# A change to a kernel

A Trainium2 kernel in Tile. Each change is traced through the code before it is run; then its result is given, and at the end why.

## The inputs

From the reference program:

~~~python
D_MODEL = 1024
BATCH = 1
SEQ = 256
DEPTH = 2
N_MIXERS = 2
EPS = 1e-6
BLOCK = 128
RET_HEADS = D_MODEL // 256
RET_DK = 256
RET_DV = 2 * RET_DK
RET_QK = RET_HEADS * RET_DK
RET_V = RET_HEADS * RET_DV
RET_IN = 2 * RET_QK + 2 * RET_V
ROPE_BASE = 10000.0
SB_HEADS = D_MODEL // 64
SB_DH = 64
SB_IN = 3 * SB_HEADS * SB_DH
D_FF = 2816
CONV_W = 3
DEPTH_2 = 1
D_MIX = D_MODEL
D_MLSTM = D_MIX // 2
D_MOBA = D_MIX - D_MLSTM
MLSTM_HEADS = 4
MLSTM_HEAD_DIM = D_MLSTM // MLSTM_HEADS
MLSTM_CHUNK = 64
CONV_WIDTH = 4
MOBA_HEADS = 8
MOBA_HEAD_DIM = D_MOBA // MOBA_HEADS
MOBA_BLOCK = 256
MOBA_TOPK = 3
MOBA_Q_CHUNK = 32
N_GROUPS = 4
EXPERTS_PER_GROUP = 8
N_EXPERTS = N_GROUPS * EXPERTS_PER_GROUP
EXPERT_TOPK = 2
D_EXPERT = 512
MOE_ROW_BLOCK = 256
IN_COLS = 4 * D_MLSTM + 2 * MLSTM_HEADS + 3 * D_MOBA
_drawn_inputs = setup_inputs
def setup_inputs(seed=0):
    out = dict(first_inputs(seed))
    for name, value in second_inputs(seed + 1).items():
        if name != "x":
            out[name + "_2"] = value
    return out
def setup_inputs(seed=0):
    import zlib
    import numpy as np
    out = dict(_drawn_inputs(seed))
    spreads = {}
    factors = {'sb_norm': 3.939,
     'b_ada_2': 3.206,
     'g_norm1_2': 8.0,
     'b_conv_2': 128.002,
     'g_mlstm_head_2': 8.0,
     'g_norm2_2': 4.693,
     'b_router_group_2': 64.0,
     'b_router_expert_2': 8.0,
     'g_final_2': 20.82}
    for name, (base, spread) in spreads.items():
        noise = np.random.default_rng([zlib.crc32(name.encode()), seed]).standard_normal(out[name].shape)
        drawn = base * np.exp(spread * noise) if base else spread * noise
        out[name] = __import__('jax').numpy.asarray(drawn.astype(out[name].dtype))
    for name, factor in factors.items():
        out[name] = (out[name] * factor).astype(out[name].dtype)
    return out
~~~

## The kernel

This version passes the check below. Parts that the changes do not touch are left out, as marked.

~~~python
import collections
import functools
from contextlib import ExitStack
import numpy as np
import concourse.bass as bass
import concourse.tile as tile
from concourse import mybir
F32 = mybir.dt.float32
F32R = mybir.dt.float32r
BF16 = mybir.dt.bfloat16
I32 = mybir.dt.int32
U32 = mybir.dt.uint32
# ... lines 13 to 15 left out
T = 256
NT = 2
D = 1024
KC = 8
EPS = 1e-6
RH = 4
FB = 22
E = 32
SL = 64
# ... lines 25 to 32 stand in the diff
        "exp": "exp_and_others"}
class Half:
    def __init__(self, st, i):
        self.st, self.i, self.q = st, i, {}
    def __getitem__(self, c):
# ... lines 38 to 41 left out
class Stream:
    def __init__(self, nc, ring, split, plan):
        self.nc, self.split, self.plan = nc, split, plan
        self.slots = [(ring, "ring", RING)] * RING
        self.at = 0
        self.nd = self.ns = self.ng = self.cur = 0
        self.raw, self.parts, self.free = {}, {}, RING
        self.done, self.tail, self.hold = set(), 0, False
        self.todo = collections.deque()
        self.quarters = [(c, h) for c, (_, _, s) in enumerate(plan) if s for h in range(4)]
        self.dve = set()
    def extend(self, pool, tag, n):
        k = (self.nd - self.at) % len(self.slots)
        self.slots = [(pool, tag, n)] * n + self.slots[k:] + self.slots[:k]
# ... lines 56 to 66 stand in the diff
            self.raw[self.nd] = t
            self.nd += 1
            self.free -= 1
    def release(self, c):
        self.raw.pop(c)
# ... lines 72 to 76 left out
    def ahead(self, n):
        while self.ns < len(self.quarters) and self.ns <= n:
# ... lines 79 to 81 left out
            src = self.raw[c][:, h * 512:h * 512 + 512]
            hi = self.split.tile([128, 512], F32R, tag="hi", name="hi", bufs=NSPLIT)
            lo = self.split.tile([128, 512], F32R, tag="lo", name="lo", bufs=NSPLIT)
# ... lines 85 to 109 left out
    def chunk(self, name):
# ... lines 111 to 113 left out
        assert self.plan[c][0] == name, (name, self.plan[c][0])
        self.cur += 1
        return c, self.raw[c]
class Body:
    COLS = {"big": 2048, "mid": 1024, "rot": 512, "row": 768, "nat": 1024, "gain": 1024, "k2": 512, "k1": 256,
            "kr": 388, "kz": 768}
    F32RS = {"big", "mid", "rot", "row"}
# ... lines 121 to 127 stand in the diff
        self.psa = None
        ctx.enter_context(tc.manual_schedule())
        self.banks("psa")
        ctx.callback(lambda: self.psa_ctx.__exit__(None, None, None))
        self.phase_ctx = None
# ... lines 133 to 140 stand in the diff
        def add(name, arr, idx=None, split=True):
            for i in (range(arr.shape[0]) if idx is None else idx):
                plan.append((name, arr[i], split))
        def ada(s, name, arr, n=8):
            add("ada", a["ada"][s], range(8 - n, 6), split=False)
            add(name, arr, [0])
            add("ada", a["ada"][s], range(6, 8), split=False)
# ... lines 148 to 186 left out
    def declare(self, pool, **bufs):
        for cls, n in bufs.items():
            self.bufs[cls] = (pool, n)
    def phase(self, name, **bufs):
        self.end_phase()
        self.phase_ctx = self.tc.tile_pool(name=name, bufs=1, side="left")
# ... lines 193 to 198 left out
    def view(self, cls, shape, name):
        pool, bufs = self.bufs[cls]
        t = pool.tile([128, self.COLS[cls]], F32R if cls in self.F32RS else F32, tag=cls, name=name, bufs=bufs)
        t = t[:, 0:int(np.prod(shape[1:]))]
        return t if len(shape) == 2 else t.rearrange("p (a b) -> p a b", a=shape[1])
    def pair(self, shape, cls, name):
        return [self.view(cls, shape, name + s) for s in "hl"]
    def small(self, name, n=2):
        return self.const.tile([128, n], F32, tag=f"sm{n}", name=name, bufs=16)
    def junk(self, n):
        return self.const.tile([128, 512], BF16, tag="junk", name="junk", bufs=1)[:, 0:n]
    def w(self, name="w"):
        return self.ps.tile([128, 512], F32, tag="w", name=name, bufs=4)
# ... lines 212 to 220 left out
    def load(self, name, shape, src, eng=None, pool=None):
        t = (pool or self.const).tile(shape, F32, name=name)
        (eng or self.nc.gpsimd).dma_start(out=t, in_=src)
        return t
    def gain(self, src):
        t = self.view("gain", [128, D], "gain")
        self.nc.gpsimd.dma_start(out=t, in_=src.partition_broadcast(128))
        return [t[:, 0:512], t[:, 512:]]
    def table(self, name):
        self.set = name
        self.nc.scalar.preload_act_table_set(SETS[name])
    def mm3(self, out, l, r, start, stop, **k):
        mm = self.nc.tensor.matmul
        mm(out, l[0], r[0], start=start, stop=False, **k)
        mm(out, l[0], r[1], start=False, stop=False, **k)
        mm(out, l[1], r[0], start=False, stop=stop, **k)
    def hilo(self, hi, lo, src):
        self.nc.scalar.activation(hi, src, AF.Copy)
        self.nc.vector.tensor_tensor(lo, src, hi.bitcast(F32), op=ALU.subtract)
    def transpose4(self, src, c0, name="tr", p=None):
        p = self.w(name) if p is None else p
        for j in range(4):
            self.nc.tensor.transpose(p[:, j * 128:j * 128 + 128], src[:, c0 + j * 128:c0 + j * 128 + 128], self.ident)
        return p
    def natural(self, name, xT, evac, mid=None):
        out = [self.w("nat_ps") for _ in range(NT)]
        for g in range(4):
# ... lines 248 to 250 left out
            for t in range(NT):
                for k in range(2):
                    kc = g * 2 + k
# ... lines 254 to 257 left out
    def transposed(self, name, xT, outs, split=False):
        if split:
            hs = [self.st.half(name) for _ in outs]
# ... lines 261 to 271 left out
    def rows(self, name, yT, accs, first, last, gate=None):
# ... lines 273 to 282 left out
        st = self.st
        hs = [st.half(name) for _ in yT]
        st.hold = True
        for i, hh in enumerate(hs):
            for h in range(2):
                part(0, i, h, hh)
        self.table(self.norm_set)
        for h in range(2):
            self.add_x(0, h, accs[0][h], gate)
            self.nh(0, h)
# ... lines 293 to 299 stand in the diff
                self.nb(0)
        self.na(1)
        st.hold = False
    def add_x(self, t, h, s, gate=None):
        nc = self.nc
        c = slice(h * 512, h * 512 + 512)
        if gate is not None:
            g = self.view("k2", [128, 512], "gx")
            nc.vector.tensor_tensor(g, s, gate[:, c], op=ALU.mult)
            s = g
        nc.vector.tensor_tensor(self.x[:, t, c], self.x[:, t, c], s, op=ALU.add)
        self.square(t, h)
    def square(self, t, h):
        if h == 0:
# ... lines 314 to 322 stand in the diff
            nc.vector.tensor_tensor(r[:, 0:1], ss[:, 0:1], ss[:, 1:2], op=ALU.add)
            return self.rsqrt(r[:, 0:1], D)
        nc.vector.tensor_scalar(r[:, 0:1], ss[:, 0:1], 1.0 / D, EPS, op0=ALU.mult, op1=ALU.add)
        if self.set == "ln":
            nc.scalar.activation(r[:, 1:2], ss[:, 1:2], AF.Ln, scale=1.0 / D, bias=r[:, 0:1])
# ... lines 328 to 334 stand in the diff
        c = s.shape[-1]
        h, y, u = [self.small(x)[:, 0:c] for x in "hyu"]
        V.tensor_scalar(h, s, 0.5 / n, 0.5 * EPS, op0=ALU.mult, op1=ALU.add)
        yi = y.bitcast(I32)
        V.tensor_scalar(yi, h.bitcast(I32), -0.5, float(0x5F3759DF - 0x00400000), op0=ALU.mult, op1=ALU.add)
        for _ in range(3):
            if eng is None:
# ... lines 342 to 360 left out
    def norm_b(self, t, y, xT):
        ps = [self.transpose4(y, h * 512, p=self.a("tr")) for h in range(2)]
# ... lines 363 to 365 left out
    def xT(self):
        return self.pair([128, KC, T], "big", "xT")
    def plain_norm(self):
        self.norm_set = "sqrt"
        y = {}
        def na(t):
            y[t] = self.norm_a(t, self.gain_next)
        def nb(t):
# ... lines 374 to 380 stand in the diff
        self.gate = more() if more else None
        self.st.ahead(self.st.ng + 1)
        self.nb(1)
        self.st.ahead(self.st.ng + 3)
        for _ in range(3):
            next(fill)
        self.fill = fill
        return self.nxT
    def filled(self):
        for _ in self.fill:
            pass
    def ada(self, s):
        nc = self.nc
        p = self.w("ada")
        for kc in range(KC):
            c, raw = self.st.chunk("ada")
            for g in range(4):
                nc.tensor.matmul(p[32 * g:32 * g + 32, 0:384], self.csil[:, kc:kc + 1].to_broadcast([128, 32]), raw[:, g * 384:g * 384 + 384],
                                 start=kc == 0, stop=kc == KC - 1)
            self.st.release(c)
            yield
        if s % 2:
            m = self.mod[:, s // 2, :]
        else:
            m = self.view("nat", [128, 384], "mod")
            nc.gpsimd.dma_start(out=m, in_=self.arr["bada"][:, s, :])
        nc.vector.tensor_tensor(m, m, p[:, 0:384], op=ALU.add)
        yield
        q = self.w("adaT")
        for j in range(3):
# ... lines 411 to 419 stand in the diff
            o = 0
            for g, lo, hi in parts:
                nc.tensor.matmul(r[:, o:o + hi - lo], self.sel[:, g, :], m[:, lo:hi], start=True, stop=True)
                o += hi - lo
            nc.scalar.activation(t[:, i * 512:i * 512 + 512], r, AF.Copy)
        return t
    def setup(self):
        nc, a = self.nc, self.arr
        V = nc.vector
# ... lines 429 to 436 left out
        zero, one = self.view("nat", [128, D], "zero"), self.const.tile([1, 128], F32, name="one")
# ... lines 438 to 442 left out
        self.gain_next = [self.a("gain") for _ in range(2)]
        for h in range(2):
            nc.tensor.matmul(self.gain_next[h], one, row[0:1, h * 512:h * 512 + 512], start=True, stop=True)
        self.ss = {}
# ... lines 447 to 460 left out
        for _ in range(n):
# ... lines 462 to 467 left out
        self.gain_next = self.gain(a["ffn_norm"][0])
# ... lines 469 to 478 left out
    def rotary(self, p):
        nc = self.nc
        src = p.rearrange("p (c t) -> p c t", c=2)
# ... lines 482 to 485 left out
        nc.vector.tensor_tensor(a, src, cos, op=ALU.mult)
        nc.vector.tensor_tensor(b, src, sin, op=ALU.mult)
# ... lines 488 to 596 left out
    def stick(self, xT):
# ... lines 598 to 603 left out
        mm = functools.partial(nc.tensor.matmul, skip_group_check=True)
        C3 = lambda t: t.rearrange("p (e c) -> p e c", e=2)
        st = {}
# ... lines 607 to 659 left out
        def av(p, o=None):
            o = self.w("av") if o is None else o
            aT, v = st.pop(("a", p)), st.pop(("v", p))
            for e in range(2):
                A = [z[:, e * 384:e * 384 + 384] for z in aT]
# ... lines 665 to 697 left out
    def affine(self, out, p, h, A, B):
        for j in range(4):
            k = h * 4 + j
            i = p[:, j * 128:j * 128 + 128]
            if h:
                self.nc.scalar.activation(out[:, j, :], i, AF.Identity, scale=A[:, k:k + 1], bias=B[:, k:k + 1])
            else:
                self.nc.vector.tensor_scalar(out[:, j, :], i, A[:, k:k + 1], B[:, k:k + 1], op0=ALU.mult, op1=ALU.add)
    def affine_T(self, t, z, A, B, xT):
        nc = self.nc
        ps = [self.transpose4(z, h * 512, p=self.a("tr")) for h in range(2)]
# ... lines 709 to 713 left out
    def entry_norm(self):
        nc = self.nc
        self.norm_set = "sqrt"
        A = self.const.tile([128, KC], F32, name="A1")
        nc.vector.scalar_tensor_tensor(A, self.modc[:, 8:16], 1.0, self.gcol[:, 0, :], op0=ALU.add, op1=ALU.mult)
        B = self.modc[:, 0:8]
        zs, xs, rs, ss = {}, {}, {}, {}
        def nh(t, h):
# ... lines 722 to 727 left out
        def na(t):
# ... lines 729 to 734 left out
            for h in range(2):
                c = slice(h * 512, h * 512 + 512)
                nc.vector.tensor_scalar(z[:, c], xs[t][:, c], rr[:, 0:1], None, op0=ALU.mult)
        def nb(t):
            if t == 0:
                self.nxT = self.xT()
            self.affine_T(t, zs[t], A, B, self.nxT)
# ... lines 742 to 748 stand in the diff
        cml = self.load("cml", [128, 1414], a["cml"], pool=pp)
        ghead = self.load("ghead", [128, 512], a["ghead"].partition_broadcast(128), pool=pp)
        self.mixc = cml, ghead, wf
    def mixers(self, xT):
        nc, a = self.nc, self.arr
        mm = nc.tensor.matmul
# ... lines 755 to 757 left out
        M2, ones = cml[:, 1158:1286], cml[:, 1286:1414]
        wg = [pp.tile([128, KC, 8], F32R, name="wg" + x) for x in "hl"]
        self.hilo(wg[0], wg[1], wf)
        small, st = self.small, self.st
        gi = pp.tile([128, NT, 8], F32, name="gi")
        lf = pp.tile([128, NT, 4], F32, name="lf")
        S = {}
# ... lines 765 to 800 left out
        def qkm_post(h):
            u, s = S.pop(("u", h)), {}
            def silu():
# ... lines 804 to 933 left out
        def mo2(i, late=False):
            for e in range(2):
                sm, su = need("p", i, e)
# ... lines 937 to 964 left out
        def nat(name, evac):
# ... lines 966 to 1015 left out
        mo3(3)
        yt(2)
        yt(3)
        self.open_experts()
# ... lines 1020 to 1034 stand in the diff
        V = nc.vector
        self.norm_set = "sqrt"
# ... lines 1037 to 1126 stand in the diff
        V.tensor_copy(inc, nb)
# ... lines 1128 to 1156 stand in the diff
        for k in range(2):
            for t in range(NT):
                b = self.mp.tile([128, 128], F32, tag="bc", name="bc", bufs=2)
                nc.vector.tensor_copy(b, src[:, t, k:k + 1].to_broadcast([128, 128]))
# ... lines 1161 to 1187 stand in the diff
        p = self.w("gu")
        for kc in range(KC):
            raw, done = chunks(kc)
            for i in range(2):
# ... lines 1192 to 1198 stand in the diff
    def h_T(self, h):
        nc = self.nc
        p = self.w("hT")
# ... lines 1202 to 1208 stand in the diff
        nc = self.nc
        p = self.w("y")
        for c in range(4):
            raw, done = chunks(c)
            for i in range(2):
                h = i ^ odd
                nc.tensor.matmul(p[64 * i:64 * i + 64, :], hT[:, c, :], raw[:, h * 512:h * 512 + 512],
                                 start=c == 0, stop=c == 3)
            done()
        return p
    def scatter_rows(self, idx, rows, wts, name):
# ... lines 1220 to 1270 stand in the diff
                    now[0] = st.chunk(name)
                    return now[0][1][:, 0:D], lambda: None
                i, raw = now[0]
# ... lines 1274 to 1320 stand in the diff
                self.add_x(t, h, accs[t][h], gate2)
# ... lines 1322 to 1328 stand in the diff
        nc, a = self.nc, self.arr
        xT = self.setup()
        self.table("silu")
        fill = self.ada(0)
        self.retention(xT, fill)
        if self.upto == 1:
            return self.dump()
        xT = self.boundary(fill, 4)
        self.table("silu")
        self.gain_next = self.gain(a["sb_norm"][0])
# ... lines 1339 to 1343 left out
        xT = self.boundary(self.ada(1))
        self.table("ln")
        self.gain_next = self.gain(a["ffn_norm"][1])
# ... lines 1347 to 1350 left out
        self.conv = self.load("conv", [128, 2 * FB, 4], a["conv"][:, 1], pool=self.pp)
        xT = self.boundary(self.ada(2))
        self.table("silu")
        self.gain_next = self.gain(a["final_norm"])
        self.entry_norm()
        self.ffn(1, xT)
        if self.upto == 4:
# ... lines 1358 to 1364 stand in the diff
            return self.dump()
        self.experts()
    def dump(self):
        self.end_phase()
        self.nc.sync.dma_start(out=self.arr["out"].rearrange("(t p) d -> p t d", p=128), in_=self.x)
# ... lines 1370 to 1373 left out
def _lay(inputs):
# ... lines 1375 to 1429 left out
    o["gcol"] = c(np.stack([g("g_norm1_2")[0], g("g_norm2_2")[0]]).reshape(2, 8, 128).transpose(2, 0, 1))
    o["g_final"] = c(g("g_final_2"))
    o["gu"] = np.stack([g("w_expert_gate_2")[0].reshape(E, 4, 2, 128, 512),
                        g("w_expert_up_2")[0].reshape(E, 4, 2, 128, 512)], 3).transpose(0, 1, 4, 2, 3, 5)
    o["gu"] = c(o["gu"].reshape(E, 4, 128, 2048))
    o["dn"] = c(g("w_expert_down_2")[0].reshape(E, 2, 2, 128, 1024).transpose(0, 1, 3, 2, 4).reshape(E, 2, 128, 2048))
# ... lines 1436 to 1447 stand in the diff
        i > j, one, full, i > j, one,
        i == j, zero, none, i == j, zero,
        NEG * (i < j), zero, none, NEG * (i < j), zero,
        i <= j, full], 1).astype(f)
    o["ident"] = np.eye(128, dtype=f)
    pos = np.arange(T, dtype=np.float64)
# ... lines 1454 to 1456 left out
    lg = np.log(1.0 - 2.0 ** (-5.0 - np.arange(RH)))
# ... lines 1458 to 1461 left out
        for kt, (off, q0) in enumerate(((0, 0), (256, 128))):
# ... lines 1463 to 1480 left out
~~~

## The check

Each version is built for the chip and then run in the instruction-level simulator with its race detector on. The run must end, and the outputs must be finite and agree with the reference within bounds. A version can fail by a data race, a semaphore race, a deadlock, NaN or inf, wrong values, a read of memory that it has not written, or a refusal by the build. The simulator fills memory that was never written with NaN and refuses most reads of bytes that still belong to an earlier tile. Tile gives a tile its slot at its first write; tiles of one tag take their slots in the order in which the code first writes them, while other ready work may be reordered; a deadlock over slots is found when the kernel is built.

## Change 1, to the kernel above

~~~diff
--- before.py
+++ after.py
@@ -25,8 +25,9 @@
 XB = 7
 NEG = -1.0e30
 RING = 8
-RING2 = 1
-RING3 = 5
+RING2 = 3
+RING3 = 6
+FAR = 4096.0
 NSPLIT = 8
 AHEAD = 6
 SETS = {"sqrt": "sqrt_and_others", "silu": "silu_and_others", "ln": "natural_log_exp_and_others",
@@ -56,11 +57,19 @@
         self.at = self.nd
         self.free += n
         self.fill()
+    def buffer(self):
+        pool, tag, n = self.slots[(self.nd - self.at) % len(self.slots)]
+        return pool.tile([128, 2048], F32, tag=tag, name=tag, bufs=n)
+    def spare(self):
+        assert self.nd >= len(self.plan) and self.free > 0
+        t = self.buffer()
+        self.nd += 1
+        self.free -= 1
+        return t
     def fill(self):
         while self.nd < len(self.plan) and self.free > 0:
-            pool, tag, n = self.slots[(self.nd - self.at) % len(self.slots)]
             src = self.plan[self.nd][1]
-            t = pool.tile([128, 2048], F32, tag=tag, name=tag, bufs=n)
+            t = self.buffer()
             w = src.shape[-1] // (4 if self.nd < 2 else 1)
             for o in range(0, src.shape[-1], w):
                 self.nc.sync.dma_start(out=t[:, o:o + w], in_=src[:, o:o + w])
@@ -121,7 +130,7 @@
     def __init__(self, ctx, tc, a, upto=99):
         self.tc, self.nc, self.arr, self.ctx, self.upto = tc, tc.nc, a, ctx, upto
         pool = lambda name, **k: ctx.enter_context(tc.tile_pool(name=name, bufs=1, **k))
-        self.bufs = {}
+        self.bufs, self.route_tiles = {}, {}
         self.const = pool("const", side="left")
         ringp = pool("ringp", side="left")
         self.ps = pool("ps", space=PSUM)
@@ -133,8 +142,10 @@
         self.right = ExitStack()
         ctx.push(self.right)
         self.xp = self.right.enter_context(tc.tile_pool(name="xp", bufs=1, side="right"))
-        self.declare(self.const, nat=3, gain=1)
+        self.declare(self.const, gain=1)
         self.declare(self.xp, big=2)
+        self.natp_ctx = tc.tile_pool(name="natp", bufs=1, side="left")
+        self.declare(self.natp_ctx.__enter__(), nat=3)
         self.st = Stream(self.nc, ringp, self.xp, self.plan())
     def plan(self):
         a, plan = self.arr, []
@@ -293,7 +304,11 @@
         self.na(0)
         for h in range(2):
             for i, hh in enumerate(hs):
+                if h and i == len(hs) // 2:
+                    self.nm(0)
                 part(1, i, h, hh)
+            if h:
+                self.nl(1)
             self.add_x(1, h, accs[1][h], gate)
             self.nh(1, h)
             if not h:
@@ -314,9 +329,9 @@
             self.ss[t] = self.small("ss")
         self.nc.scalar.activation(self.junk(512), self.x[:, t, h * 512:h * 512 + 512], AF.Square,
                                   accum_out=self.ss[t][:, h:h + 1])
-    def rstd_x(self, t):
-        return self.rstd(self.ss[t])
-    def rstd(self, ss):
+    def rstd_x(self, t, out=None):
+        return self.rstd(self.ss[t], out)
+    def rstd(self, ss, out=None):
         nc = self.nc
         r = self.small("rs")
         if self.set == "exp":
@@ -328,7 +343,9 @@
             nc.scalar.activation(r[:, 1:2], r[:, 1:2], AF.Exp, scale=-0.5)
         else:
             nc.scalar.activation(r[:, 1:2], ss[:, 1:2], AF.Sqrt, scale=1.0 / D, bias=r[:, 0:1])
-            nc.vector.reciprocal(r[:, 1:2], r[:, 1:2])
+            out = r[:, 1:2] if out is None else out
+            nc.vector.reciprocal(out, r[:, 1:2])
+            return out
         return r[:, 1:2]
     def rsqrt(self, s, n, sign=False, eng=None):
         V = eng or self.nc.vector
@@ -374,7 +391,10 @@
             if t == 0:
                 self.nxT = self.xT()
             self.norm_b(t, y[t], self.nxT)
-        self.nh, self.na, self.nb = lambda t, h: None, na, nb
+        self.hooks(na, nb)
+    def hooks(self, na, nb, nh=None, nm=None, nl=None):
+        none = lambda *a: None
+        self.nh, self.na, self.nb, self.nm, self.nl = nh or none, na, nb, nm or none, nl or none
     def boundary(self, fill, n=8, more=None):
         for _ in range(n - 2):
             next(fill)
@@ -411,9 +431,8 @@
             nc.tensor.transpose(q[:, j * 128:j * 128 + 128], m[:, j * 128:j * 128 + 128], self.ident)
         nc.vector.tensor_copy(self.modc[:, s * 12:s * 12 + 12].rearrange("p (g j) -> p g j", g=4),
                               q[:, 0:384].rearrange("p (j g r) -> p g j r", j=3, r=32)[:, :, :, 0])
-    def spread(self, s, cls):
-        nc = self.nc
-        t = self.view(cls, [128, D], "gate")
+    def spread(self, s, t):
+        nc = self.nc
         m = self.mod[:, s // 2, :]
         for i, parts in enumerate((((1, 128, 384), (2, 0, 256)), ((2, 256, 384), (3, 0, 384)))):
             r = self.w("gate")
@@ -742,7 +761,7 @@
             for h in range(2):
                 c = slice(h * 512, h * 512 + 512)
                 nc.gpsimd.tensor_scalar(self.x[:, t, c], xs[t][:, c], rs[t], None, op0=ALU.mult)
-        self.nh, self.na, self.nb = nh, na, nb
+        self.hooks(na, nb, nh)
     def mix_consts(self):
         a, pp = self.arr, self.pp
         wf = self.load("wgf", [128, KC, 8], a["w_gates"], pool=pp)
@@ -1020,15 +1039,19 @@
         self.router_norm()
         self.rows("mix", [[z[:, j, :] for z in yT] for j in range(4, 8)], accs, False, True, gate=self.gate)
     def open_experts(self):
-        a = self.arr
+        nc, a = self.nc, self.arr
         self.end_phase()
+        self.natp_ctx.__exit__(None, None, None)
         mp = self.mp = self.ctx.enter_context(self.tc.tile_pool(name="mp", bufs=1, side="left"))
         self.declare(mp, k2=2)
-        tt = self.tt = {}
-        for n, shape in (("wr", [128, KC, 36]), ("br", [128, 36]), ("iota", [128, T]), ("lt", [128, 128]),
-                         ("on", [128, 128]), ("pidx", [128, 36])):
-            src = a[n].partition_broadcast(128) if n == "br" else a[n]
-            tt[n] = self.load(n, shape, src, pool=mp)
+        rc = self.load("rc", [128, 482], a["rc"], pool=mp)
+        cols, o = {}, 0
+        for n, w in (("io", 129), ("first", 32), ("past", 32), ("slot", 32), ("xslot", 1), ("lt", 128), ("on", 128)):
+            cols[n] = rc[:, o:o + w]
+            o += w
+        self.rc = cols
+        self.wr = self.load("wr", [128, KC, 36], a["wr"], pool=mp)
+        self.br = self.load("br", [128, 36], a["br"].partition_broadcast(128), pool=mp)
         self.st.extend(mp, "ring2", RING2)
     def router_norm(self):
         nc = self.nc
@@ -1037,90 +1060,123 @@
         A = self.A2 = self.mp.tile([128, KC], F32, name="A2")
         V.scalar_tensor_tensor(A, self.modc[:, 32:40], 1.0, self.gcol[:, 1, :], op0=ALU.add, op1=ALU.mult)
         B = self.B2 = self.modc[:, 24:32]
-        z = self.z = [None, None]
-        hT = [self.mp.tile([128, 4, T], F32, tag="Y", name="hx", bufs=2) for _ in range(2)]
+        p = self.w("brp")
+        for kc in range(KC):
+            nc.tensor.matmul(p[:, 0:36], B[:, kc:kc + 1].to_broadcast([128, 128]), self.wr[:, kc, :],
+                             start=kc == 0, stop=kc == KC - 1)
+        V.tensor_tensor(self.br, self.br, p[:, 0:36], op=ALU.add)
+        V.tensor_tensor(self.wr, self.wr, A[:, :, None].to_broadcast([128, KC, 36]), op=ALU.mult)
+        self.rx = self.mp.tile([128, NT], F32, name="rx")
+        hT, ps = {}, {}
         def na(t):
-            r = self.rstd_x(t)
-            z[t] = self.view("nat", [128, D], "z2")
-            for h in range(2):
-                c = slice(h * 512, h * 512 + 512)
-                V.tensor_scalar(z[t][:, c], self.x[:, t, c], r, None, op0=ALU.mult)
+            if t == 0:
+                self.rstd_x(t, self.rx[:, t:t + 1])
+        def tr(t, h, act):
+            if h == 0:
+                hT[t] = self.mp.tile([128, KC, 128], F32, tag=("Y", "xgp")[t], name="hx", bufs=1)
+            p = self.transpose4(self.x[:, t, :], h * 512, p=self.w("tr"))
+            c = slice(h * 4, h * 4 + 4)
+            p = p.rearrange("p (j t) -> p j t", j=4)
+            if act:
+                nc.scalar.activation(hT[t][:, c, :], p, AF.Copy)
+            else:
+                V.tensor_copy(hT[t][:, c, :], p)
         def nb(t):
-            if t == 0:
-                self.logits = self.w("logits")
-            ps = [self.transpose4(z[t], h * 512, p=self.w("tr")) for h in range(2)]
-            for h, p in enumerate(ps):
-                self.affine(hT[h][:, :, t * 128:t * 128 + 128], p, h, A, B)
+            tr(t, 0, True)
+            tr(t, 1, False)
+        def logits(t):
+            p = self.w("logits")
             for kc in range(KC):
-                nc.tensor.matmul(self.logits[:, t * 36:t * 36 + 36], hT[kc // 4][:, kc % 4, t * 128:t * 128 + 128],
-                                 self.tt["wr"][:, kc, :], start=kc == 0, stop=kc == KC - 1)
-        self.nh, self.na, self.nb = lambda t, h: None, na, nb
-    def route(self):
-        nc, tt = self.nc, self.tt
+                nc.tensor.matmul(p[:, 0:36], hT[t][:, kc, :], self.wr[:, kc, :], start=kc == 0, stop=kc == KC - 1)
+            return p
+        def last():
+            tr(1, 1, False)
+            self.rstd_x(1, self.rx[:, 1:2])
+            self.table("exp")
+            q = self.rank(0)
+            p = logits(1)
+            self.position(0, q)
+            self.choose(1, p)
+            self.position(1, self.rank(1))
+        self.last = last
+        self.hooks(na, nb, nm=lambda t: self.choose(t, logits(t)), nl=lambda t: tr(t, 0, True))
+    def rt(self, name, *shape, dt=F32):
+        if name not in self.route_tiles:
+            self.route_tiles[name] = self.mp.tile([128, *shape], dt, name=name)
+        return self.route_tiles[name]
+    def choose(self, t, p):
+        nc, rc = self.nc, self.rc
         V = nc.vector
-        sm = lambda name, *shape, dt=F32: self.mp.tile([128, *shape], dt, name=name)
-        mm = nc.tensor.matmul
-        p = self.logits
-        lg = p[:, 0:72].rearrange("p (t c) -> p t c", t=NT)
-        gp, eb = sm("gp", NT, 8), sm("eb", NT, 32)
-        br = lambda lo, hi: tt["br"][:, None, lo:hi].to_broadcast([128, NT, hi - lo])
-        V.memset(gp, NEG)
-        V.tensor_tensor(gp[:, :, 0:4], lg[:, :, 0:4], br(0, 4), op=ALU.add)
-        V.tensor_tensor(eb, lg[:, :, 4:36], br(4, 36), op=ALU.add)
-        gm, gx, em, ex = sm("gm", NT, 8), sm("gx", NT, 8, dt=U32), sm("em", NT, 8), sm("ex", NT, 8, dt=U32)
-        gi, ei = sm("gif", NT, 1), sm("eif", NT, 2)
-        for t in range(NT):
-            V.max(gm[:, t, :], gp[:, t, :])
-            V.max_index(gx[:, t, :], gm[:, t, :], gp[:, t, :])
-        V.tensor_copy(gi, gx[:, :, 0:1])
-        pen = sm("pen", NT, 4)
-        io = tt["iota"]
-        V.tensor_tensor(pen, io[:, None, 0:4].to_broadcast([128, NT, 4]), gi.to_broadcast([128, NT, 4]),
-                        op=ALU.is_equal)
-        V.tensor_scalar(pen, pen, 1.0, -NEG, op0=ALU.subtract, op1=ALU.mult)
-        for t in range(NT):
-            e3 = eb[:, t, :].rearrange("p (g e) -> p g e", g=4)
-            V.tensor_tensor(e3, e3, pen[:, t, :, None].to_broadcast([128, 4, 8]), op=ALU.add)
-            V.max(em[:, t, :], eb[:, t, :])
-            V.max_index(ex[:, t, :], em[:, t, :], eb[:, t, :])
-        V.tensor_copy(ei, ex[:, :, 0:2])
-        OH = [sm(f"oh{k}", NT, 32) for k in range(2)]
+        rt = self.rt
+        gp, eb, gm, em = rt("gp", NT, 8), rt("eb", NT, 32), rt("gm", NT, 8), rt("em", NT, 8)
+        gx, ex = rt("gx", NT, 8, dt=U32), rt("ex", NT, 8, dt=U32)
+        gi, ei = rt("gi", NT, 1), rt("ei", NT, 2)
+        OH = [rt(f"oh{k}", NT, 32) for k in range(2)]
+        M, pen = rt("M", NT, 32), rt("pen", NT, 4)
+        if t == 0:
+            V.memset(gp, NEG)
+        r = self.rx[:, t:t + 1]
+        V.scalar_tensor_tensor(gp[:, t, 0:4], p[:, 0:4], r, self.br[:, 0:4], op0=ALU.mult, op1=ALU.add)
+        V.scalar_tensor_tensor(eb[:, t, :], p[:, 4:36], r, self.br[:, 4:36], op0=ALU.mult, op1=ALU.add)
+        V.max(gm[:, t, :], gp[:, t, :])
+        V.max_index(gx[:, t, :], gm[:, t, :], gp[:, t, :])
+        V.tensor_copy(gi[:, t, :], gx[:, t, 0:1])
+        V.tensor_scalar(pen[:, t, :], rc["io"][:, 0:4], gi[:, t, :], NEG, op0=ALU.not_equal, op1=ALU.mult)
+        e3 = eb[:, t, :].rearrange("p (g e) -> p g e", g=4)
+        V.tensor_tensor(e3, e3, pen[:, t, :, None].to_broadcast([128, 4, 8]), op=ALU.add)
+        V.max(em[:, t, :], eb[:, t, :])
+        V.max_index(ex[:, t, :], em[:, t, :], eb[:, t, :])
+        V.tensor_copy(ei[:, t, :], ex[:, t, 0:2])
+        io = rc["io"][:, 0:32]
+        V.tensor_scalar(OH[0][:, t, :], io, ei[:, t, 0:1], None, op0=ALU.is_equal)
+        V.scalar_tensor_tensor(M[:, t, :], io, ei[:, t, 1:2], OH[0][:, t, :], op0=ALU.is_equal, op1=ALU.add)
+        V.tensor_scalar(OH[1][:, t, :], io, ei[:, t, 1:2], None, op0=ALU.is_equal)
+    def rank(self, t):
+        mm, rc, M = self.nc.tensor.matmul, self.rc, self.rt("M")
+        q = self.w("next")[:, 0:32]
+        mm(q, rc["on"][0:1, :], rc["first"][0:1, :], start=True, stop=False)
+        if t:
+            mm(q, rc["on"], M[:, 0, :], start=False, stop=False)
+        mm(q, rc["lt"], M[:, t, :], start=False, stop=True)
+        return q
+    def position(self, t, q):
+        V, rt = self.nc.vector, self.rt
+        lim, tmp, pos = rt("lim", 32), rt("tmp", 32), rt("pos", NT, 2)
+        V.tensor_tensor(lim, q, self.rc["past"], op=ALU.is_ge)
+        V.scalar_tensor_tensor(lim, lim, FAR, q, op0=ALU.mult, op1=ALU.add)
         for k in range(2):
-            V.tensor_tensor(OH[k], io[:, None, 0:32].to_broadcast([128, NT, 32]),
-                            ei[:, :, k:k + 1].to_broadcast([128, NT, 32]), op=ALU.is_equal)
-        M = sm("M", NT, 32)
-        V.tensor_tensor(M, OH[0], OH[1], op=ALU.add)
-        p = self.w("cum")
-        mm(p[:, 0:32], tt["lt"], M[:, 0, :], start=True, stop=True)
-        mm(p[:, 32:64], tt["on"], M[:, 0, :], start=True, stop=False)
-        mm(p[:, 32:64], tt["lt"], M[:, 1, :], start=False, stop=True)
-        mm(p[:, 64:96], tt["on"], M[:, 0, :], start=True, stop=False)
-        mm(p[:, 64:96], tt["on"], M[:, 1, :], start=False, stop=True)
-        rank = sm("rank", NT, 2)
-        tmp = sm("tmp", 32)
-        for t in range(NT):
-            for k in range(2):
-                V.scalar_tensor_tensor(tmp, OH[k][:, t, :], 1.0, p[:, t * 32:t * 32 + 32], op0=ALU.mult,
-                                       op1=ALU.mult, accum_out=rank[:, t, k:k + 1])
-        ok, pos = sm("ok", NT, 2), sm("pos", NT, 2)
-        V.tensor_scalar(ok, rank, float(SL), None, op0=ALU.is_lt)
-        V.scalar_tensor_tensor(pos, ei, float(SL), rank, op0=ALU.mult, op1=ALU.add)
-        V.scalar_tensor_tensor(pos, pos, 1.0, ok, op0=ALU.add, op1=ALU.mult)
-        V.tensor_scalar(pos, pos, 1.0, None, op0=ALU.subtract)
-        self.pos = pos
-        yield
-        ng, se, wt, d = sm("ng", NT), sm("se", NT), sm("wt", NT, 2), sm("d", NT)
-        V.tensor_scalar(ng, gm[:, :, 0], -1.0, None, op0=ALU.mult)
-        ge = sm("ge", 4)
+            V.scalar_tensor_tensor(tmp, rt(f"oh{k}")[:, t, :], 1.0, lim, op0=ALU.mult, op1=ALU.mult,
+                                   accum_out=pos[:, t, k:k + 1])
+    def weights(self):
+        nc = self.nc
+        P, rt = nc.gpsimd, self.rt
+        gm, em, gp = rt("gm"), rt("em"), rt("gp")
+        ng, se, d, ge = rt("ng", NT), rt("se", NT), rt("d", NT), rt("ge", 4)
+        P.tensor_scalar(ng, gm[:, :, 0], -1.0, None, op0=ALU.mult)
         for t in range(NT):
             nc.scalar.activation(ge, gp[:, t, 0:4], AF.Exp, bias=ng[:, t:t + 1], accum_out=se[:, t:t + 1])
-        V.tensor_tensor(d, em[:, :, 1], em[:, :, 0], op=ALU.subtract)
+        P.tensor_tensor(d, em[:, :, 1], em[:, :, 0], op=ALU.subtract)
         nc.scalar.activation(d, d, AF.Exp)
+    def route_rest(self):
+        nc, rc, rt = self.nc, self.rc, self.rt
+        V = nc.vector
+        pos, ei = rt("pos"), rt("ei")
+        OH = [rt("oh0"), rt("oh1")]
+        se, d, wt = rt("se"), rt("d"), rt("wt", NT, 2)
         V.scalar_tensor_tensor(se, d, 1.0, se, op0=ALU.add, op1=ALU.mult)
         V.reciprocal(wt[:, :, 0], se)
         V.tensor_tensor(wt[:, :, 1], wt[:, :, 0], d, op=ALU.mult)
-        cnt, nb, inc, inc2 = sm("cnt", 32), sm("nb", 32), sm("inc", 32), sm("inc2", 32)
-        V.tensor_copy(cnt, p[:, 64:96])
+        self.rowsb = [rt(name, 2 * T) for name in ("posr", "wtr")]
+        for r, src in zip(self.rowsb, (pos, wt)):
+            yield
+            self.spread_rows(r, src)
+        yield
+        p = self.w("count")[:, 0:32]
+        M = rt("M")
+        for t in range(NT):
+            nc.tensor.matmul(p, rc["on"], M[:, t, :], start=t == 0, stop=t == NT - 1)
+        cnt, nb, inc, inc2 = rt("cnt", 32), rt("nb", 32), rt("inc", 32), rt("inc2", 32)
+        V.tensor_copy(cnt, p)
         V.tensor_scalar(nb, cnt, float(SL), None, op0=ALU.is_gt)
         for j in (2, 3):
             V.scalar_tensor_tensor(nb, cnt, float(j * SL), nb, op0=ALU.is_gt, op1=ALU.add)
@@ -1128,29 +1184,28 @@
         for sft in (1, 2, 4, 8, 16):
             V.tensor_copy(inc2, inc)
             V.tensor_tensor(inc[:, sft:], inc2[:, sft:], inc2[:, :32 - sft], op=ALU.add)
-        off = sm("off", 32)
+        yield
+        off, tmp = rt("off", 32), rt("tmp")
         V.tensor_tensor(off, inc, nb, op=ALU.subtract)
-        xo, xp = sm("xo", NT, 2), sm("xp", NT, 2)
+        xo, xp, ok = rt("xo", NT, 2), rt("xp", NT, 2), rt("ok", NT, 2)
         for t in range(NT):
             for k in range(2):
                 V.scalar_tensor_tensor(tmp, OH[k][:, t, :], 1.0, off, op0=ALU.mult, op1=ALU.mult,
                                        accum_out=xo[:, t, k:k + 1])
-        V.scalar_tensor_tensor(xp, xo, float(SL), rank, op0=ALU.mult, op1=ALU.add)
-        V.tensor_scalar(xp, xp, float(SL - 1), None, op0=ALU.subtract)
-        V.tensor_scalar(ok, ok, -1.0, 1.0, op0=ALU.mult, op1=ALU.add)
+        V.tensor_scalar(ok, pos, FAR, None, op0=ALU.is_ge)
+        V.tensor_tensor(xo, xo, ei, op=ALU.subtract)
+        V.scalar_tensor_tensor(xp, xo, float(SL), pos, op0=ALU.mult, op1=ALU.add)
+        V.tensor_scalar(xp, xp, -(FAR + SL), None, op0=ALU.add)
         V.tensor_tensor(xp, xp, ok, op=ALU.mult)
-        V.tensor_scalar(xp, xp, 1.0, None, op0=ALU.subtract)
         self.xpos = xp
-        tab = sm("tab", 9)
+        yield
+        tab = rt("tab", 9)
         for i in range(8):
             V.tensor_scalar(tmp, inc, float(i), 0.0, op0=ALU.is_le, op1=ALU.add, accum_out=tab[:, i:i + 1])
         V.tensor_scalar(tab[:, 0:8], tab[:, 0:8], float(E - 1), None, op0=ALU.min)
         V.tensor_copy(tab[:, 8:9], inc[:, 31:32])
-        self.tabi = sm("tabi", 9, dt=I32)
+        self.tabi = rt("tabi", 9, dt=I32)
         V.tensor_copy(self.tabi, tab)
-        self.rowsb = [sm(name, 2 * T) for name in ("posr", "wtr")]
-        for r, src in zip(self.rowsb, (pos, wt)):
-            self.spread_rows(r, src)
     def spread_rows(self, r, src):
         nc = self.nc
         p = self.w("rows")
@@ -1161,27 +1216,37 @@
                 o = k * T + t * 128
                 nc.tensor.matmul(p[:, o:o + 128], b, self.ident, start=True, stop=True)
         nc.scalar.activation(r, p, AF.Copy)
-    def gather(self, pos, io, add, n, tag, bufs):
-        nc = self.nc
-        oh = self.mp.tile([128, NT, n], F32, tag=f"goh{n}", name="goh", bufs=2)
-        o1 = self.mp.tile([128, NT, n], F32, tag=f"goh{n}", name="go1", bufs=2)
-        for t in range(NT):
+    def one_hot(self, pos, first, n, ts=range(NT)):
+        V = self.nc.vector
+        pq = pos
+        if first:
+            pq = self.small("pq", 4).rearrange("p (t k) -> p t k", t=NT)
+            V.tensor_scalar(pq, pos, -float(first), None, op0=ALU.add)
+        oh, o1 = [self.mp.tile([128, NT, 128], F32, tag="goh", name="goh", bufs=2)[:, :, 0:n] for _ in range(2)]
+        for t in ts:
             for k, d in enumerate((oh, o1)):
-                nc.vector.tensor_scalar(d[:, t, :], io, add, pos[:, t, k:k + 1], op0=ALU.add, op1=ALU.is_equal)
-        nc.vector.tensor_tensor(oh, oh, o1, op=ALU.add)
-        xg = self.mp.tile([128, KC, n], F32, tag=tag, name="xg", bufs=bufs)
-        per = 512 // n
-        for k0 in range(0, KC, per):
+                V.tensor_scalar(d[:, t, :], self.rc["io"][:, 1:n + 1], pq[:, t, k:k + 1], self.rx[:, t:t + 1],
+                                op0=ALU.is_equal, op1=ALU.mult)
+        V.tensor_tensor(oh, oh, o1, op=ALU.add)
+        return oh
+    def gather(self, oh, n):
+        nc = self.nc
+        xg = self.mp.tile([128, KC, 128], F32, tag="xgp", name="xg", bufs=1)[:, :, 0:n]
+        for k0 in range(0, KC, 4):
             p = self.w("xg")
-            for j in range(per):
+            for t in range(NT):
+                for j in range(4):
+                    kc = k0 + j
+                    nc.tensor.matmul(p[:, j * n:j * n + n], self.x[:, t, kc * 128:kc * 128 + 128], oh[:, t, :],
+                                     start=t + j == 0, stop=t + j == NT + 2, skip_group_check=True)
+            for j in range(4):
                 kc = k0 + j
-                for t in range(NT):
-                    nc.tensor.matmul(p[:, j * n:j * n + n], self.z[t][:, kc * 128:kc * 128 + 128], oh[:, t, :],
-                                     start=t == 0, stop=t == NT - 1)
-            for j in range(per):
-                kc = k0 + j
-                nc.scalar.activation(xg[:, kc, :], p[:, j * n:j * n + n], AF.Identity,
-                                     scale=self.A2[:, kc:kc + 1], bias=self.B2[:, kc:kc + 1])
+                A, B = self.A2[:, kc:kc + 1], self.B2[:, kc:kc + 1]
+                i, o = p[:, j * n:j * n + n], xg[:, kc, :]
+                if k0:
+                    nc.vector.tensor_scalar(o, i, A, B, op0=ALU.mult, op1=ALU.add)
+                else:
+                    nc.scalar.activation(o, i, AF.Identity, scale=A, bias=B)
         return xg
     def gate_up(self, xs, chunks):
         nc = self.nc
@@ -1192,7 +1257,7 @@
                 nc.tensor.matmul(p[64 * i:64 * i + 64, :], xs(kc), raw[:, i * 512:i * 512 + 512],
                                  start=kc == 0, stop=kc == KC - 1)
             done()
-        h = self.mp.tile([128, 512], F32, tag="h", name="h", bufs=2)
+        h = self.mp.tile([128, 512], F32, tag="h", name="h", bufs=1)
         nc.scalar.activation(h[64:128, :], p[0:64, :], AF.Silu)
         nc.vector.tensor_tensor(h[64:128, :], h[64:128, :], p[64:128, :], op=ALU.mult)
         return h
@@ -1202,7 +1267,7 @@
         for j in range(4):
             nc.tensor.transpose(p[:, j * 64:j * 64 + 64], h[64:128, j * 128:j * 128 + 128],
                                 self.ident[64:128, 64:128])
-        hT = self.mp.tile([128, 4, 64], F32, tag="hT", name="hT", bufs=2)
+        hT = self.mp.tile([128, 4, 64], F32, tag="hT", name="hT", bufs=1)
         nc.vector.tensor_copy(hT, p[:, 0:256].rearrange("p (j s) -> p j s", j=4))
         return hT
     def down(self, hT, chunks, odd):
@@ -1220,51 +1285,53 @@
         nc = self.nc
         u = self.mp.tile([128, 2 * T], F32, tag="k2", name="su", bufs=2)
         nc.vector.scalar_tensor_tensor(u, rows, idx, wts, op0=ALU.is_equal, op1=ALU.mult)
-        s = self.mp.tile([128, T], F32, tag="S", name=name, bufs=4)
+        s = self.mp.tile([128, T], F32, tag="S", name=name, bufs=2)
         nc.vector.tensor_tensor(s, u[:, 0:T], u[:, T:], op=ALU.add)
         return s
-    def overflow(self, tt, gate2):
+    def overflow(self, gate2):
         nc, a, tc, mp = self.nc, self.arr, self.tc, self.mp
+        sums, ow, u = [self.st.spare() for _ in range(3)]
+        sums = sums.rearrange("p (t d) -> p t d", t=NT)
+        rows, u = u[:, 0:512], u[:, 512:1024]
         n = nc.values_load(self.tabi[0:1, 8:9], min_val=0, max_val=XB)
         with tc.If(n > 0):
+            nc.vector.memset(sums, 0.0)
             with tc.For_i(0, n, 1):
                 ev = nc.values_load(self.tabi[0:1, 0:1], engines=(mybir.EngineType.SP,), min_val=0, max_val=E - 1)
                 def loads(src):
                     def get(c):
-                        t = mp.tile([128, D], F32, tag="ow", name="ow", bufs=1)
+                        t = ow[:, c % 2 * D:c % 2 * D + D]
                         nc.sync.dma_start(out=t, in_=src[bass.ds(ev, 1), c // 2, :, c % 2 * D:c % 2 * D + D])
                         return t, lambda: None
                     return get
-                xg = self.gather(self.xpos, tt["iota"][:, 0:SL], 0.0, SL, "xgs", 1)
+                xg = self.gather(self.one_hot(self.xpos, 0, SL), SL)
                 h = self.gate_up(lambda kc: xg[:, kc, :], loads(a["gu"]))
                 p = self.down(self.h_T(h), loads(a["dn"]), 0)
-                y = mp.tile([128, 512], F32, tag="h", name="ys", bufs=2)
+                y = mp.tile([128, 512], F32, tag="h", name="ys", bufs=1)
                 nc.scalar.activation(y, p, AF.Copy)
-                rows = mp.tile([128, 2 * T], F32, tag="k2", name="xr", bufs=2)
                 self.spread_rows(rows, self.xpos)
-                s = self.scatter_rows(tt["pidx"][:, 32:33], rows, self.rowsb[1], "Sx")
+                s = self.scatter_rows(self.rc["xslot"], rows, self.rowsb[1], "Sx")
                 for t in range(NT):
                     for j in range(2):
                         o = self.w("ox")
                         r = slice(64 * j, 64 * j + 64)
                         nc.tensor.matmul(o, s[r, t * 128:t * 128 + 128], y[r, :], start=True, stop=True)
-                        u = mp.tile([128, 512], F32, tag="k2", name="ou", bufs=2)
                         c = slice(j * 512, j * 512 + 512)
                         nc.vector.tensor_tensor(u, o, gate2[:, c], op=ALU.mult)
-                        nc.vector.tensor_tensor(self.x[:, t, c], self.x[:, t, c], u, op=ALU.add)
+                        nc.vector.tensor_tensor(sums[:, t, c], sums[:, t, c], u, op=ALU.add)
                 nc.vector.tensor_scalar(self.xpos, self.xpos, float(SL), None, op0=ALU.subtract)
                 t8 = mp.tile([128, 8], I32, tag="t8", name="t8", bufs=1)
                 nc.vector.tensor_copy(t8[:, 0:7], self.tabi[:, 1:8])
                 nc.vector.tensor_copy(self.tabi[:, 0:7], t8[:, 0:7])
+            nc.vector.tensor_tensor(self.x, self.x, sums, op=ALU.add)
     def experts(self):
-        nc, a, st, mp, tt = self.nc, self.arr, self.st, self.mp, self.tt
+        nc, a, st, mp = self.nc, self.arr, self.st, self.mp
+        self.last()
         self.right.close()
         r3 = self.ctx.enter_context(self.tc.tile_pool(name="r3", bufs=1, side="right"))
         st.extend(r3, "ring3", RING3)
-        self.nb(1)
-        route = self.route()
-        next(route)
-        S, Y, xg, hs, hTs = {}, {}, {}, {}, {}
+        pos = self.rt("pos")
+        S, Y, xg, oh, hs, hTs = {}, {}, {}, {}, {}, {}
         def stream(name):
             def get(c):
                 if c % 2 == 0:
@@ -1274,47 +1341,53 @@
                 return raw[:, D:], lambda: st.release(i)
             now = [None]
             return get
-        def prep(q):
-            xg[q] = self.gather(self.pos, tt["iota"][:, 0:128], float(q * 128), 128, "xgp", 2)
+        def hot(q):
+            oh[q] = self.one_hot(pos, q * 128, 128)
         def slots(p):
-            S[p] = [self.scatter_rows(tt["pidx"][:, j * 16 + p:j * 16 + p + 1], self.rowsb[0], self.rowsb[1], "S")
+            S[p] = [self.scatter_rows(self.rc["slot"][:, j * 16 + p:j * 16 + p + 1], *self.rowsb, "S")
                     for j in range(2)]
-            Y[p] = mp.tile([128, 2, 512], F32, tag="Y", name="Y", bufs=2)
         def dn(e):
             p = self.down(hTs.pop(e), stream("dn"), e % 2)
-            y = Y[e // 2]
-            o = e % 2
+            if e % 2 == 0:
+                Y[0] = mp.tile([128, 2, 512], F32, tag="Y", name="Y", bufs=1)
+            y, o = Y[0], e % 2
             nc.scalar.activation(y[0:64, o, :], p[0:64, :], AF.Copy)
             nc.scalar.activation(y[64:128, 1 - o, :], p[64:128, :], AF.Copy)
         def sc(p):
-            s, y = S.pop(p), Y.pop(p)
+            s, y = S.pop(p), Y.pop(0)
             for t in range(NT):
                 for j in range(2):
                     nc.tensor.matmul(accs[t][j], s[j][:, t * 128:t * 128 + 128], y[:, j, :], start=p == 0,
                                      stop=p == E // 2 - 1)
-        prep(0)
-        self.gain_next = self.gain(a["g_final"])
+        hot(0)
+        self.weights()
+        self.table("silu")
+        xg[0] = self.gather(oh.pop(0), 128)
+        rest = self.route_rest()
         accs = self.accs()
-        for e in range(E + 2):
+        for e in range(E + 1):
+            q, odd = e // 2, e % 2
             if e < E:
-                hs[e] = self.gate_up(lambda kc: xg[e // 2][:, kc, (e % 2) * SL:(e % 2) * SL + SL], stream("gu"))
-                if e == 0:
-                    for _ in route:
-                        pass
-                    self.table("silu")
-                    gate2 = self.spread(3, "nat")
-                if e % 2 == 0:
-                    slots(e // 2)
-            if 1 <= e <= E:
+                hs[e] = self.gate_up(lambda kc: xg[q][:, kc, odd * SL:odd * SL + SL], stream("gu"))
+                if odd:
+                    slots(q)
+                    if q + 1 < E // 2:
+                        hot(q + 1)
+            if e:
                 dn(e - 1)
             if e < E:
                 hTs[e] = self.h_T(hs.pop(e))
-                if e % 2 == 0 and e + 2 < E:
-                    prep(e // 2 + 1)
-            if e >= 3 and e % 2 == 1:
-                sc((e - 3) // 2)
-            if e == 9:
-                self.overflow(tt, gate2)
+            if odd and q + 1 < E // 2:
+                xg[q + 1] = self.gather(oh.pop(q + 1), 128)
+            if e and not odd:
+                sc(q - 1)
+            for _ in range(1 if e else 3):
+                next(rest, None)
+            if e == E - 2:
+                gain = st.spare()
+                nc.sync.dma_start(out=gain[:, 0:D], in_=a["g_final"].partition_broadcast(128))
+                gate2 = self.spread(3, gain[:, D:])
+                self.overflow(gate2)
         self.table("sqrt")
         for t in range(NT):
             for h in range(2):
@@ -1322,7 +1395,7 @@
             r = self.rstd_x(t)
             for h in range(2):
                 c = slice(h * 512, h * 512 + 512)
-                nc.vector.scalar_tensor_tensor(self.x[:, t, c], self.x[:, t, c], r, self.gain_next[h],
+                nc.vector.scalar_tensor_tensor(self.x[:, t, c], self.x[:, t, c], r, gain[:, c],
                                                op0=ALU.mult, op1=ALU.mult)
                 nc.sync.dma_start(out=a["out"][t * 128:t * 128 + 128, c], in_=self.x[:, t, c])
     def run(self):
@@ -1358,7 +1431,7 @@
             return self.dump()
         self.phase("mix", mid=4, rot=6, row=3, kr=6, k2=4)
         self.mix_consts()
-        xT = self.boundary(self.ada(3), more=lambda: self.spread(1, "gain"))
+        xT = self.boundary(self.ada(3), more=lambda: self.spread(1, self.view("gain", [128, D], "gate")))
         self.table("ln")
         self.mixers(xT)
         if self.upto == 5:
@@ -1436,12 +1509,11 @@
     w = np.concatenate([g("w_router_group_2")[0], g("w_router_expert_2")[0]], 1)
     o["wr"] = c(w.reshape(8, 128, 36).transpose(1, 0, 2))
     o["br"] = np.concatenate([g("b_router_group_2")[0], g("b_router_expert_2")[0]])
-    o["iota"] = c(np.broadcast_to(np.arange(T, dtype=f), (128, T)))
     i, j = np.arange(128)[:, None], np.arange(128)[None, :]
-    o["lt"] = (i < j).astype(f)
-    o["on"] = np.ones((128, 128), f)
-    p16 = np.arange(16)[None, :] * 128
-    o["pidx"] = np.concatenate([p16 + i, p16 + (i + 64) % 128, i % 64, i, i, i], 1).astype(f)
+    first = 1 + SL * np.arange(E)[None, :] + 0 * i
+    p16 = 1 + np.arange(16)[None, :] * 128
+    o["rc"] = np.concatenate([np.arange(129)[None, :] + 0 * i, first, first + SL, p16 + i, p16 + (i + 64) % 128,
+                              1 + i % 64, i < j, np.ones((128, 128))], 1).astype(f)
     one, zero = np.ones((128, 1)), np.zeros((128, 1))
     full, none = np.ones((128, 128)), np.zeros((128, 128))
     o["cml"] = np.concatenate([
~~~

### Trace

1. Hunks in order.
- Constants: RING2 1→3, RING3 5→6, FAR.
- `Stream.buffer`/`spare`: unfilled ring tiles, no DMA.
- `Body`: `route_tiles`; tag `nat` moves to pool `natp`, closed in `open_experts`.
- `rows`: hooks `nm(0)`, `nl(1)`.
- `rstd`: optional `out`; `hooks` defaults; `spread` takes its tile.
- `open_experts`: one `rc` [128,482], `wr`, `br`.
- `router_norm`: A folded into `wr`, B into `br`; `hT` under tags Y and xgp, bufs 1; `last`.
- `choose`, `rank`, `position`, `weights`, `route_rest`; the helper `rt`.
- `one_hot`, `gather` reading `self.x`; tags h, hT, Y bufs 1, S bufs 2.
- `overflow`: three spares, `sums`.
- `experts`: `self.last()` before `self.right.close()`, new loop, `gain` spare.
- `_lay`: `rc`.

2. `rc` widths: 129+32+32+32+1+128+128 = 482. The host concatenation has the order io, first, past, slot, xslot, lt, on, matching the slices.

3. Does `rt(name)` without a shape ever allocate? Call order: `rows` runs `nm(0)` → `choose(0)`, which creates gp, eb, gm, em, gx, ex, gi, ei, oh0, oh1, M, pen with shapes. `rank` reads `rt("M")` afterwards. `position(0)` creates lim, tmp, pos. `weights` creates se and d before `route_rest` starts. Every shapeless call finds a cached tile. Each tile is written per t before its read; `gp` columns 4:8 come from `V.memset(gp, NEG)` at t=0.

4. Router algebra. Old logits: (x·r·A + B)·W + b. New: `br += B·W` through `B[:, kc:kc + 1].to_broadcast([128, 128])` as lhsT, a broadcast form TensorE reads from SBUF; then `wr *= A`, traced after those reads; then `p * r + br`. Equal. `rx[:,0]` is written in `na(0)`, before `nm(0)`; `rx[:,1]` in `last`, before `choose(1)`. `out` takes effect only in the sqrt branch. `rows` calls `self.table(self.norm_set)` with "sqrt", and `last` calls `rstd_x(1, ...)` before `self.table("exp")`, so `rx` is written both times.

5. Order in `rows` with four halves: h=0 ends with `nb(0)`, giving `hT[0]` both halves from finished `x[:,0]`. At h=1, i=2: `nm(0)`. `nl(1)` transposes columns 0:512 of `x[:,1]`, finished by `add_x(1,0)`. `tr(1,1)` in `last` follows `add_x(1,1)`. `ss[1]` is complete by then.

6. PSUM tag w, bufs 4. In `last`: tr, `q`, `p` (logits), the second `rank`: `q` is read by `position(0)` while only `p` joins it. `rank(0)` opens with a K=1 matmul `start=True` over 128 output partitions, then accumulates. One group per bank, and all write the same tile from row position 0.

7. Position arithmetic. q = 1+64e+rank. `past` = 65+64e, so `is_ge` holds at rank ≥ 64 and adds 4096. Expert 5, rank 3: pos 324; `hot(2)` subtracts 256 → 68, matched by `io[:, 1:129]` at column 67 = 64+3, the odd half. `slot` for p=2, j=0, partition 67: 257+67 = 324. Overflowed positions, ≥ 4161, exceed every slot value (max 2048).
Overflow: xp = (off−e)·64 + 4097+64e+rank − 4160 = 64·off + rank − 63. Rank 64, off 0 gives 1, column 0, `xslot` 1. Non-overflow tokens give 0, matching neither `io[:,1:]` nor `xslot`, and go negative on later trips.

8. `gather` flags: `start=t + j == 0`, disjoint columns j·n. The Trainium skill, page "PSUM — Partial Sum Buffer", states that `first_mm` clears the whole bank's bits on the written quadrants, and that later groups in disjoint columns then overwrite on first touch. t=0, j=0 clears all 128 partitions; j=1..3 overwrite; t=1 adds. `stop` at t+j==4 is the last matmul. `one_hot` uses two fp32 pointer scalars, the same dtype; r is folded into the one-hot, and each slot column has at most one token.

9. Does `gather` read `x` after it is changed? `overflow` adds `sums` to `x` only after its loop, at e=30. The last main gather, `xg[15]`, is traced at e=29. Inside the loop `x` is only read. `sums` is zeroed inside the `If` before use. The order holds. That `x` lies outside the closed `right` pools rests on unprinted lines; the final norm already uses it after the close.

10. Tag xgp, bufs 1. `hT[1]` is released after `logits(1)`, then `xg[0]`. `xg[q+1]` is written at e=2q+1 after both `gate_up` readers of `xg[q]`. At e=30 the overflow gather allocates tag xgp inside the loop. `xg[15]` was allocated at e=29 and is read by `gate_up` at e=30 and again at e=31: `hs[e] = self.gate_up(lambda kc: xg[q][:, kc, odd * SL:odd * SL + SL], ...)` with q=15, odd=1. That reader is traced after `self.overflow(gate2)`. So `xg[15]` is live across the overflow block, and the only xgp slot is held.

11. Follow it. The old code gave the overflow gather its own tag, `"xgs"`; the new `gather` fixes `tag="xgp"` and `bufs=1`. The overflow `xg` needs the slot, which frees only after `gate_up(31)`. Can `gate_up(31)` be moved before the `If`? It needs `xg[15]`, its gu chunks and a w bank for its matmuls, but its last reader is a matmul writing `p = self.w("gu")`. Tiles of tag w are first written in code order, so that `p` comes after the overflow's `w("xg")`, `w("gu")`, `w("ox")` tiles. With four w slots, the overflow's two `w("xg")` tiles can be written but are freed only by evacuation into the overflow `xg`; its `w("gu")` first write reads that `xg`. The chain: overflow `xg` waits on `gate_up(31)`, whose `p` waits behind overflow `w("gu")`, which waits on overflow `xg`. This is a cycle over slots, independent of n at run time.

12. Tag hT, bufs 1, shows the same thing. `hTs[30] = self.h_T(...)` is allocated at e=30 before `overflow`, and read by `dn(30)` at e=31. The overflow's `self.h_T(h)` needs a second hT slot; with the old `bufs=2` it had one. `dn(30)` writes a later `w("y")`, so a second cycle exists. Tags h, Y, S and goh are free at that point: `hs[30]` consumed, `sc(14)` done at e=30, `oh[15]` consumed.

13. Spares. `spare` asserts all chunks issued and `free > 0`. Capacity is 8+3+6 = 17. At e=30 after `dn(29)`, unreleased: dn30 (2), gu31 (4), dn31 (2) = 8, leaving 9 free if `release` refills, in lines left out. Four spares fit the count; which slot each takes follows the ring rotation. SBUF totals cannot be formed from the printed lines.

14. Weighing. Arithmetic and first writes close. The single xgp and hT slots are held across `overflow` by readers traced after it, which forms a slot cycle on every schedule, found at build. A space refusal is possible but not shown. Forecast: deadlock over slots.

Verdict before the run: it deadlocks (chance of passing: 14 in 100).

### Result

The version deadlocked.

~~~text
DeadlockException: Deadlock detected!
Tile xg_13010 (needed by I-12979, BassTileConditionalBlock from kernel.py::1297) is waiting for a slot of tag 'xgp' of pool 'mp' (bufs=1); all of that tag's slots are held by xg_12883.
If the tiles on a line above must be live at the same time, raise bufs= for their tag or give some of them another tag.
  line 1549, in kernel: with tile.TileContext(nc) as tc:
~~~

## Trying a fix

Steps 10 and 11 found this fault. The waiting `xg_13010` is the `xg` of the overflow block at line 1297, the holder `xg_12883` is `xg[15]`, and `xgp` has `bufs=1`. Step 12's `hT` cycle is the same slip, so `overflow` must follow `dn(31)` and `sc(15)`, when `S` is free too.

~~~diff
--- before.py
+++ after.py
@@ -1388,5 +1388,5 @@
                 nc.sync.dma_start(out=gain[:, 0:D], in_=a["g_final"].partition_broadcast(128))
                 gate2 = self.spread(3, gain[:, D:])
-                self.overflow(gate2)
+        self.overflow(gate2)
         self.table("sqrt")
         for t in range(NT):
~~~

After the loop `gate_up(31)`, `dn(31)` and `sc(15)` have been traced, so `xgp`, `h`, `hT`, `Y` and `S` have no later reader and the block can take their single slots. `gain` and `gate2` stay live in their spare; three more spares fit among 17 buffers. No tile or byte is added, and `x` is still read before `sums` joins it. A space refusal or a numeric fault hidden by the deadlock remains possible, but the cycle itself is closed. Chance of passing: 77 in 100.

The patched version passed the check.

The pass confirms that the printed placement of `overflow`, with the one `xgp` slot, caused the deadlock. It does not show that `hT` alone deadlocks, and the patched version was not run on a chip. The patch cures the fault and gives up the placement at `e == E - 2`, inside the loop. The cause's "must follow `dn(31)` and `sc(15)`" is too strong: at e=30 `S` is free, and `xg` and `hT` buffers of the overflow's own would also open both cycles, if the space allows. The try's "their single slots" is wrong for `S`, which has `bufs=2`.

## Why change 1 failed

A `tc.If` block is scheduled as one unit, and a slot frees only after its tile's last reader. A reader traced after the block cannot free a slot for it when that reader's own `self.w("gu")` tile must first be written after the block's tiles of tag w.

The earlier kernel also ran `overflow` mid-loop, at `e == 9`. The separate tag `"xgs"`, `bufs=2` on `hT` and `bufs=4` on `S` protected it.

On a chip. The build stops while the instructions are being ordered, so no program exists and nothing reaches a chip.

The trace in hindsight. Steps 10 and 11 decided it, and step 12 carried the same count to `hT`; that `hT` alone deadlocks was not run. One clause of step 11 is false: the overflow's two `w("xg")` tiles cannot be written ahead, because the block is one unit and does not start without its xgp slot. Steps 9, 13 and 14 left doubts that rested on unprinted lines. The patched version keeps the pool sizes and the pool of `x`, so its pass settles the space doubt and the use of `x`. Step 13's count of four spares at e=30 is not tested by the patched version, which takes only the `gain` spare there and the other three after the loop.

To carry over. When a change lowers the `bufs` of a tag, merges tags or moves a `tc.If` block that allocates them, list each tile of the tag that is written before the block and still has a reader traced after it. Where those readers cannot be moved before the block, the slots that these tiles leave must at least be enough for the tiles of the tag that the block holds at once.
